# A change to a kernel

A Trainium2 kernel in raw Bass. Each change is traced through the code before it is run; then its result is given, and at the end why.

## The inputs

From the reference program:

~~~python
D_MODEL = 1024
BATCH = 1
SEQ = 1024
DEPTH = 2
GRID_W = 64
CTX_LEN = 256
F32 = jnp.float32
ALPHA = (2.0 * DEPTH) ** 0.25
BETA = (8.0 * DEPTH) ** -0.25
LN_EPS = 1e-5
NORM_EPS = 1e-6
NEG = -1e30
GLA_HEADS = 4
GLA_DK = 64
GLA_DV = 128
GLA_RANK = 16
GLA_TAU = 16.0
GLA_CHUNK = 64
NA_HEADS = 8
NA_DH = 64
NA_KH = 8
NA_KW = 16
ML_HEADS = 4
ML_DQK = 64
ML_DV = 128
ML_CHUNK = 64
SW_HEADS = 8
SW_KV_HEADS = 2
SW_DH = 64
SW_WINDOW = 128
SW_BLOCK = 128
ROPE_BASE = 10000.0
GLA_W = GLA_HEADS * GLA_DV
NA_W = NA_HEADS * NA_DH
ML_W = ML_HEADS * ML_DV
SW_W = SW_HEADS * SW_DH
EVEN_SPLITS = (GLA_HEADS * GLA_DK, GLA_HEADS * GLA_DK, GLA_W, GLA_W, 2 * GLA_RANK, NA_W, NA_W, NA_W, NA_W)
ODD_SPLITS = (ML_HEADS * ML_DQK, ML_HEADS * ML_DQK, ML_W, ML_W, 4 * ML_HEADS, SW_W, SW_KV_HEADS * SW_DH, SW_KV_HEADS * SW_DH, SW_W)
EVEN_IN = sum(EVEN_SPLITS)
ODD_IN = sum(ODD_SPLITS)
EVEN_OUT = GLA_W + NA_W
ODD_OUT = ML_W + SW_W
N_EVEN = (DEPTH + 1) // 2
N_ODD = DEPTH // 2
def setup_inputs(seed: int = 0) -> dict:
    key = jax.random.key(seed)
    ks = jax.random.split(key, 20)
    def nrm(k, shape, scale):
        return jax.random.normal(k, shape, F32) * scale
    ml_base = jnp.stack([jnp.full((ML_HEADS,), -1.0, F32), jnp.linspace(3.0, 6.0, ML_HEADS, dtype=F32)])
    return {
        'x': nrm(ks[0], (BATCH, SEQ, D_MODEL), 1.0),
        'c': nrm(ks[1], (BATCH, D_MODEL), 1.0),
        'ctx': nrm(ks[2], (BATCH, CTX_LEN, D_MODEL), 1.0),
        'c_ctx': nrm(ks[3], (D_MODEL,), 1.0),
        'w_ada': nrm(ks[4], (DEPTH, D_MODEL, 3 * D_MODEL), 0.5 * D_MODEL ** -0.5),
        'b_ada': nrm(ks[5], (DEPTH, 3 * D_MODEL), 0.02),
        'ln_g': 1.0 + nrm(ks[6], (DEPTH, D_MODEL), 0.02),
        'ln_b': nrm(ks[7], (DEPTH, D_MODEL), 0.02),
        'w_in_even': nrm(ks[8], (N_EVEN, D_MODEL, EVEN_IN), D_MODEL ** -0.5),
        'w_out_even': nrm(ks[9], (N_EVEN, EVEN_OUT, D_MODEL), BETA * EVEN_OUT ** -0.5),
        'gla_gate_w': nrm(ks[10], (N_EVEN, 2, GLA_RANK, GLA_HEADS * GLA_DK), GLA_RANK ** -0.5),
        'gla_gate_b': 2.0 + nrm(ks[11], (N_EVEN, 2, GLA_HEADS * GLA_DK), 0.1),
        'gla_norm_g': 1.0 + nrm(ks[12], (N_EVEN, GLA_W), 0.02),
        'na_rpb': nrm(ks[13], (N_EVEN, NA_HEADS, 2 * NA_KH - 1, 2 * NA_KW - 1), 0.1),
        'w_in_odd': nrm(ks[14], (N_ODD, D_MODEL, ODD_IN), D_MODEL ** -0.5),
        'w_out_odd': nrm(ks[15], (N_ODD, ODD_OUT, D_MODEL), BETA * ODD_OUT ** -0.5),
        'ml_gate_b': ml_base[None, None] + nrm(ks[16], (N_ODD, 2, 2, ML_HEADS), 0.1),
        'ml_norm_g': 1.0 + nrm(ks[17], (N_ODD, ML_W), 0.02),
        'sw_sink': nrm(ks[18], (N_ODD, SW_HEADS), 0.5),
    }
def setup_inputs(seed=0):
    import zlib
    import numpy as np
    out = dict(_drawn_inputs(seed))
    spreads = {}
    factors = {'ctx': 3.936,
     'c_ctx': 3.433,
     'b_ada': 6.716,
     'gla_gate_w': 4.282,
     'gla_gate_b': 8.0,
     'gla_norm_g': 38.57,
     'na_rpb': 64.0,
     'ml_norm_g': 60.042,
     'sw_sink': 64.0}
    for name, (base, spread) in spreads.items():
        noise = np.random.default_rng([zlib.crc32(name.encode()), seed]).standard_normal(out[name].shape)
        drawn = base * np.exp(spread * noise) if base else spread * noise
        out[name] = jnp.asarray(drawn.astype(out[name].dtype))
    for name, factor in factors.items():
        out[name] = (out[name] * factor).astype(out[name].dtype)
    return out
~~~

## The kernel

This version passes the check below. Parts that the changes do not touch are left out, as marked.

~~~python
from collections import namedtuple
from contextlib import ExitStack
import numpy as np
import concourse.bass as bass
from concourse import mybir
ALU = mybir.AluOpType
ACT = mybir.ActivationFunctionType
AX_X = mybir.AxisListType.X
F32 = mybir.dt.float32
P = 128
D = 1024
KT = D // P
LAT = 1024
CTX = 256
T = CTX + LAT
# ... lines 16 to 44 left out
VG = 8 * 3 + CT
GATE_ROWS = 64
WBUFS = 5
CHUNKS_ALL = [(0, CTX), (CTX, 512), (CTX + 512, 512)]
# ... lines 49 to 62 left out
TILE_PAIRS = ((("gate", 1, 4), ("gate", 1, 5)), (("sw", 0, "q"), ("sw", 1, "q")), (("gate", 1, 6), ("gate", 1, 7)),
              (("gate", 1, 0), ("gate", 1, 1)), (("sw", 2, "q"), ("sw", 3, "q")), (("gate", 1, 2), ("gate", 1, 3)))
# ... lines 65 to 117 left out
BEHIND = ("rope", "vgather", "gate_sums", "token_parts", "token_last", "tile_sum", "quarter_gated", "quarter_turned")
def interleave(main, filler):
# ... lines 120 to 136 left out
    def both_banks():
        return 0 < done < len(units) and any(x[0] == "pair" and x[3] and x[2] in (6, 4) for x in units[done])
# ... lines 139 to 198 left out
def project(kind, dest, chunks):
    out = []
    for t0, n in chunks:
        bank, stage = Slot(), Slot()
        out += [("mm", kind, dest, t0, n, bank, stage, part) for part in range(4)]
        if dest in ("rq", "kk") and t0 >= CTX:
# ... lines 205 to 209 left out
def values(group, j):
    return project((group, j, "v0"), "vt", [(t0, 2 * P) for t0 in range(0, T, 2 * P)])
# ... lines 212 to 232 left out
    out, at = [], 0
# ... lines 234 to 238 left out
        at = to
# ... lines 240 to 313 left out
    kind = TILE_PAIRS[g][0]
    return kind[0] == "gate" and not early_gate(*kind[1:])
def pair_products(gs, following=None):
    out, behind = [], []
    for n, g in enumerate(gs):
# ... lines 319 to 321 left out
        rows = [[("pair", g, m, part, slot[m], stage.get(m))] for m in PRODUCTS for part in range(2)]
        rows[0] += behind
        name = "quarter_gated" if TILE_PAIRS[g][0][0] == "gate" else "quarter_turned"
        places = {2: 7, 5: 10, 4: 13} if name == "quarter_gated" else {2: 6, 5: 10, 4: 12}
        for m, at in places.items():
# ... lines 327 to 329 left out
        after = gs[n + 1] if n + 1 < len(gs) else following
# ... lines 331 to 344 left out
    out, at, used = [], 0, 0
    for n, e in enumerate(ends):
        out += products[at:e]
        at = e
# ... lines 349 to 355 left out
def cut_after(steps, n):
    at = [i for i, x in enumerate(steps) if x[0] == "pair"][n]
    return steps[:at], steps[at:]
ROW_PARTS = ((0, CTX + 512), (CTX + 512, T))
def make_schedule():
# ... lines 361 to 381 left out
    q, k, v = project(("ml", 0, "q"), "q", CHUNKS_LAT), project(("ml", 0, "k"), "k", CHUNKS_ALL), values("ml", 0)
# ... lines 383 to 387 left out
    q = project(("ml", 1, "q"), "q", CHUNKS_LAT)
# ... lines 389 to 391 left out
    k, v = project(("ml", 1, "k"), "k", CHUNKS_ALL), values("ml", 1)
    vv, kk = project(("sw", 0, "v"), "vv", CHUNKS_ALL), project(("sw", 0, "k"), "kk", CHUNKS_ALL)
    first = k[:4] + v[:8] + k[4:8] + vv[:4] + k[8:] + v[8:] + vv[4:]
    for x in range(4):
        first.insert(12 + 8 * x, ("token_parts", 1, x))
    second = kk + [("tile_sum", 0, x) for x in range(3)]
    early, behind = pair_products((0, 1, 2), 3)
    third = second[-3:] + sum(early, [])
    at = third.index(next(x for x in third if x[0] == "pair" and x[2] == 6))
    third[at:at] = [("token_last", 1, k) for k in range(4)]
# ... lines 402 to 406 left out
    turned = [x[0] for x in three].index("quarter_turned") + 1
# ... lines 408 to 414 left out
        at = last.index(("top", ("att", 1, j, i), unit_of(("att", 1, j, i)), 1)) + 1
# ... lines 416 to 424 left out
    for n, st in enumerate(s):
        if st[0] == "pair":
            last_use[st[4]] = n
    for n, st in enumerate(s):
# ... lines 429 to 443 left out
        at = {"mm": 5, "ada": 3, "ada_turn": 3, "lin_turn": 2, "rows_turn": 2, "gate0": 2, "gate_sums": 2, "gates": 3, "gates_sum": 3, "fast": 5, "pair": 4}.get(st[0])
        if at is not None and st[at] is not None:
            fresh, slot = st[at] not in banks, st[at]
            st[at] = banks.setdefault(st[at], len(banks))
            if fresh:
# ... lines 449 to 453 left out
                if st[0] == "pair":
                    in_use[b] = last_use[slot]
            elif st[0] == "pair":
                BANK_TURN[BANK_OF[st[at]]] = n
        if st[0] in ("mm", "rope"):
            staged = st[2] == "gate" or (st[2] in ("rq", "kk") and st[3] >= CTX)
# ... lines 460 to 462 left out
        if st[0] == "pair" and st[5] is not None:
            st[5] = stages.setdefault(st[5], len(stages))
        if st[0] in ("quarter_gated", "quarter_turned"):
# ... lines 466 to 473 left out
for _s in SCHEDULE:
    for _k in ([("ada", _s[1], _f) for _f in _s[2]] if _s[0] == "ada" else [_s[1]] if _s[0] == "mm" else
               list(TILE_PAIRS[_s[1]]) if _s[0] == "tile_sum" and _s[2] == 0 else
               [("out", _s[1], 2 * _s[3] + (_s[4] == 4), _s[2])] if _s[0] == "fast" and _s[4] in (1, 4) else []):
        if _k not in FIRST and _k != ("lr",) and _k not in PLAN:
            PLAN += [_k, (*_k[:2], "v1")] if _k[2:] == ("v0",) else [_k]
# ... lines 480 to 489 left out
LAST_STAGES = [sorted([s[6] for s in SCHEDULE[:[x[:2] for x in SCHEDULE].index(("fast", l))]
                       if s[0] == "mm" and s[7] == 0 and s[6] is not None]
                      + [s[5] for s in SCHEDULE[:[x[:2] for x in SCHEDULE].index(("fast", l))]
                         if s[0] == "pair" and s[3] == 0 and s[5] is not None])[-2:] for l in range(DEPTH)]
def pair_slot(kind):
    order = [("gla", 0), ("gla", 1), ("na", 0), ("na", 1), ("na", 2), ("na", 3), ("ml", 0), ("ml", 1),
             ("sw", 0), ("sw", 1), ("sw", 2), ("sw", 3)]
    n = order.index(kind[:2])
    return n % 2, (order[n - 2] if n >= 2 else None)
def readers(pair):
    if pair[0] in ("gla", "ml"):
        return [("lin_pe", pair[0] == "ml", pair[1]), ("lin_dve", pair[0] == "ml", pair[1])]
    return [("att_pe", int(pair[0] == "sw"), pair[1])]
def before(uid, n=1):
# ... lines 504 to 527 left out
    def at(self, key):
        name, value = self.known[key] if self.known is not None else ("vector_done", 1)
        return self.sems[name], value
# ... lines 531 to 537 left out
def build(nc, a, known):
    with ExitStack() as stack:
# ... lines 540 to 545 left out
        at, up = c.at, c.up
        hT = sb("hT", [P, KT, T])
        yT = sb("yT", [P, KT, T])
        weights = sb("weights", [P, WBUFS, KT, P])
        pair = sb("pair", [P, 2, 2 * T + VG * P])
# ... lines 551 to 581 left out
        def pq(slot):
            return pair[:, slot, 0:T]
        def pk(slot):
            return pair[:, slot, T:2 * T]
        def pv(slot):
            return pair[:, slot, 2 * T:2 * T + NT * 2 * VW].rearrange("p (t h w) -> p t h w", t=NT, h=2)
        def pg(slot):
            return pair[:, slot, 2 * T:].rearrange("p (c n) -> p c n", n=P)
# ... lines 590 to 593 left out
        def lin_slot(l, p):
            return pair_slot(("ml" if l else "gla", p))[0]
        def att_slot(l, j):
            return pair_slot(("sw" if l else "na", j))[0]
# ... lines 598 to 642 left out
        def lin(at, n=2):
# ... lines 644 to 703 left out
        def raw_tile(l, f):
# ... lines 705 to 708 left out
            return pair[:, slot, o:o + D]
# ... lines 710 to 712 left out
        def token_part(m, k):
# ... lines 714 to 716 left out
            if m == 4 and k == 2:
                ap, k = pair[:, 1, 2 * T + VG * P - HALF:], 0
# ... lines 719 to 723 left out
        def half_at(x):
            return slice(CTX + x * HALF, CTX + (x + 1) * HALF)
        def tile_of(g, x):
            return weights[:, WEIGHT_AT[TILE_PAIRS[g][x]] % WBUFS, :, :]
        def rotated_queries(j):
            return pair[:, 0, 2 * T - CTX:3 * T - CTX] if j == 1 else pq(j % 2)
# ... lines 730 to 732 left out
        def token_sum(l, ps, m):
# ... lines 734 to 739 left out
            elif ps == 0:
                ap = (pair[:, 0, 4 * D:5 * D], pair[:, 1, 4 * D:5 * D], kvT[:, 0:D])[x]
# ... lines 742 to 758 left out
        first_at = ([yT[:, :, :].rearrange("p k t -> p (k t)")[:, x * D:(x + 1) * D] for x in range(8)]
                    + [work[:, x * D:(x + 1) * D] for x in range(4)]
                    + [pair[:, 1, x * D:(x + 1) * D] for x in range(4)])
# ... lines 762 to 784 left out
        def _(sp):
# ... lines 786 to 837 left out
            def gather_values(j):
# ... lines 839 to 847 left out
                sp.dma_start(pg(slot)[:, 24:26, :], a["values"][j, 0:CTX, :].rearrange("(t p) n -> p t n", p=P)).then_inc(
                    *up(f"values_loaded{j % 2}", ("filled", "na", j, "v"), by=16))
# ... lines 850 to 854 left out
            def load_x(k):
                if k < KT:
                    sp.dma_start(hT[:, k, :], a["xT"][k]).then_inc(*up(f"x_loaded{k}", ("x", k), by=16))
# ... lines 858 to 870 left out
            for s in SCHEDULE:
# ... lines 872 to 876 left out
                if s[0] == "mm" and LAST_PRODUCT.get(s[1]) == s:
                    load_weights(WEIGHT_AT[s[1]] + WBUFS + (s[1][2:] == ("v0",)))
                if s[0] == "fast" and s[4] == 1:
                    load_residuals(RESID_AT[(s[1], 2 * s[3] + 1, FAST[s[1]][s[2]][0])] + 3, s[1])
                if s[0] == "pair" and s[2] == 3 and s[3]:
# ... lines 882 to 938 left out
        def _(pe):
# ... lines 940 to 967 left out
            def s_early(k):
                pe.wait_ge(*at(("modulated", k)))
                for n, w in enumerate(("q", "k")):
                    if k == 0:
                        pe.wait_ge(*at(("weight", n)))
                    for t0, m in CHUNKS_ALL:
                        last = nc.tensor.matmul(early_bank(w, t0), weights[:, n, k, :], hT[:, k, t0:t0 + m],
# ... lines 975 to 1019 left out
            def s_mm(kind, dest, t0, n, u, stage, part):
                w = WEIGHT_AT.get(kind)
                src = yT if dest == "out" else hT
                if part == 0:
# ... lines 1024 to 1027 left out
                    if kind[:2] == ("ml", 0):
# ... lines 1029 to 1034 left out
                if dest in ("vt", "vv", "v"):
                    runs = [(x, k) for x in range(n // P) for k in range(KT)]
                    lo, hi = sorted((w % WBUFS, (w + 1) % WBUFS))
                    for x, k in runs[part * len(runs) // 4:(part + 1) * len(runs) // 4]:
                        tokens = hT[:, k, t0 + x * P:t0 + (x + 1) * P]
# ... lines 1040 to 1075 left out
            def s_pair(g, m, part, u, stage):
                one, two = tile_of(g, 0), tile_of(g, 1)
                left = {1: one[:, 0:4], 6: sum_two, 2: one[:, 4:8], 7: two[:, 0:4], 5: sum_one, 4: two[:, 4:8], 3: one[:, 4:8]}[m]
                if part == 0:
# ... lines 1080 to 1084 left out
                    if m == 6:
                        pe.wait_ge(*at(("token_parts", 1, 3)))
# ... lines 1087 to 1091 left out
                    if m == 7:
                        pe.wait_ge(*at(("token_last", 1, 3)))
# ... lines 1094 to 1100 left out
                for k in range(2 * part, 2 * part + 2):
                    if m in (6, 5, 4):
                        right = token_part(m, k)
                    else:
                        right = halves(hT[:, k + (4 if m in (2, 3) else 0), half_at(m in (7, 3))])
                    begins = k == 0 and (m in (1, 6, 7, 5) or (m == 4 and not kept_apart(g)))
                    last = nc.tensor.matmul(to, left[:, k, :], right, start=begins, stop=(k == 3), skip_group_check=True)
                if part:
                    used = {4: 1, 3: 0}.get(m)
                    done(last, ("pair", g, m), *([("weight_used", WEIGHT_AT[TILE_PAIRS[g][used]])] if used is not None else []))
            def s_gates(t0, n, u, stage):
# ... lines 1112 to 1115 left out
                for k in range(KT):
                    rows = slice(32 * (k % 4), 32 * (k % 4) + 32)
                    last = nc.tensor.matmul(PJ[BANK_OF[u]][rows, 0:n], tables[:, GATES_AT + 32 * k:GATES_AT + 32 * (k + 1)],
                                            hT[:, k, t0:t0 + n], start=(k < 4), stop=(k >= 4))
# ... lines 1120 to 1125 left out
            def s_scores(uid, unit):
                _, l, j, i = uid
                if i == 0:
                    for w in (("rq",) if l else ("q", "k")):
                        pe.wait_ge(*at(("filled", "sw" if l else "na", j, w)))
                    if l:
                        pe.wait_ge(*at(("filled", "sw", 0, "kk")))
                        pe.wait_ge(*at(("filled", "sw", 0, "vv")))
# ... lines 1134 to 1174 left out
            def s_pv(uid, unit):
                _, l, j, i = uid
                vals = kvV[:, :, :] if l else pg(att_slot(l, j))
                if l == 0 and i == 0:
                    pe.wait_ge(*at(("filled", "na", j, "v")))
# ... lines 1180 to 1193 left out
            def s_gate0(x, u):
                if x == 0:
                    pe.wait_ge(*at(("filled_lr",)))
                    pe.wait_ge(*at(("loaded", "consts")))
                    for w in ("q", "k"):
                        pe.wait_ge(*at(("filled", "gla", 0, w)))
# ... lines 1200 to 1207 left out
            def s_ml_keys(q):
                p, i = q["p"], q["i"]
                if i == 0:
                    for w in ("q", "k", "v0"):
                        pe.wait_ge(*at(("filled", "ml", p, w)))
# ... lines 1213 to 1269 left out
                        last = nc.tensor.matmul(out_of(1, h, x), buf(q, "at")[:, o:o + P], pv(lin_slot(1, p))[:, t, h, 0:VW],
                                                start=False, stop=True, skip_group_check=True)
# ... lines 1272 to 1306 left out
                            last = nc.tensor.matmul(out_of(l, h, x)[r, :], buf(q, "at")[r, o:o + CHUNK],
                                                    pv(lin_slot(l, p))[r, t, h, 0:P], start=False,
                                                    stop=False, skip_group_check=True)
                done(last, ("inside", l, p, i))
            def s_lin_chunk(q, n):
# ... lines 1312 to 1315 left out
                if n == 0 and i == 0:
                    pe.wait_ge(*at(("filled", "gla", p, "v0")))
# ... lines 1318 to 1364 left out
            part = {"setup": s_setup, "ada": s_ada, "ada_turn": s_ada_turn, "early": s_early,
                    "mm": s_mm, "fast": s_fast, "gates": s_gates, "gates_sum": s_gates_sum, "scores": s_scores,
                    "ptrans": s_ptrans, "pv": s_pv, "gate0": s_gate0, "pair": s_pair,
# ... lines 1368 to 1375 left out
        def _(dve):
            V = nc.vector
            def link(ins, *keys):
                ins.then_inc(*up("vector_done", *keys))
                dve.wait_ge(*c.last("vector_done"))
# ... lines 1381 to 1409 left out
            def s_modulate(k):
                dve.wait_ge(*at(("x", k)))
                for w, (t0, n) in ((1, (0, CTX)), (0, (CTX, LAT))):
                    link(V.tensor_scalar(hT[:, k, t0:t0 + n], hT[:, k, t0:t0 + n], mods[:, 0, 8 + k, w:w + 1],
                                         mods[:, 0, k, w:w + 1], ALU.mult, ALU.add),
                         *([] if w else [("modulated", k)]))
            def s_mm(kind, dest, t0, n, u, stage, part):
# ... lines 1417 to 1419 left out
                if dest == "vt":
# ... lines 1421 to 1424 left out
                    link(V.tensor_copy(value_tiles(kind, t0), two_tiles(u)), ("proj_free", u),
                         *([("filled", *kind)] if t0 + n == T else []))
# ... lines 1427 to 1440 left out
                elif dest == "out":
# ... lines 1442 to 1446 left out
                    link(V.scalar_tensor_tensor(out=hT[:, f, t0:t0 + n], in0=ps, scalar=mods[:, l, 16 + f, w:w + 1],
                                                in1=x_stage[i % 4][:, 0:n], op0=ALU.mult, op1=ALU.add),
                         ("proj_free", u), ("resid_used", i))
                    if f:
                        link(V.tensor_tensor(total(t0, n), hT[:, 0, t0:t0 + n] if f == 1 else total(t0, n),
                                             hT[:, f, t0:t0 + n], ALU.add), ("total", l, f, t0))
            def s_wsum(l, g, x):
# ... lines 1454 to 1457 left out
                elif x == 1:
                    link(V.tensor_tensor(a21, a11, a21, ALU.subtract))
                elif x == 2:
                    link(V.tensor_tensor(a11, a22, a11, ALU.subtract))
                else:
                    link(V.tensor_tensor(a12, a12, a11, ALU.subtract), ("wsum", l, g))
            def s_tsum(l, ps, x):
                t0, n = FAST[l][ps]
                b11, b12, b21, b22 = (yT[:, k:k + 4, t:t + n] for k in (0, 4) for t in (t0, t0 + n))
                t1, t2, t4 = (token_sum(l, ps, m) for m in (5, 6, 4))
                if x == 0:
                    if l == 0:
                        dve.wait_ge(*at(("att_pe", 0, 3)))
                    link(V.tensor_tensor(t1, b12, b11, ALU.subtract))
                elif x == 1:
                    link(V.tensor_tensor(t2, b22, t1, ALU.subtract))
                elif x == 2:
                    link(V.tensor_tensor(b12, b22, b12, ALU.subtract))
                else:
                    link(V.tensor_tensor(t4, b21, t2, ALU.subtract), ("tsum", l, ps))
            def s_fast(l, ps, g, m, u):
# ... lines 1479 to 1491 left out
                def total_of(f):
                    link(V.tensor_tensor(total(t0, 2 * n), hT[:, 0, t0:t0 + 2 * n] if f == 1 else total(t0, 2 * n),
                                         hT[:, f, t0:t0 + 2 * n], ALU.add),
# ... lines 1495 to 1505 left out
                elif m == 7:
# ... lines 1507 to 1509 left out
                    add(hT[:, f2, t0 + n:t0 + 2 * n], u3, f2, 1, res22)
                elif m == 2:
                    add(hT[:, f1, t0:t0 + n], ps_, f1, 0, res11, ("proj_free", u))
                elif m == 3:
                    add(hT[:, f1, t0 + n:t0 + 2 * n], ps_, f1, 1, res12, ("proj_free", u), ("resid_used", r1))
                    if g:
                        total_of(f1)
                elif m == 4:
                    add(hT[:, f2, t0:t0 + n], ps_, f2, 0, res21, ("proj_free", u), ("resid_used", r2))
                    total_of(f2)
            def s_rope(kind, dest, t0, n, u, stage):
                dve.wait_ge(*at(("staged", stage)))
                if kind == ("sw", 0, "k") and t0 == CTX:
                    dve.wait_ge(*at(("tables",)))
                st = vstage[:, stage % 2, 0:n]
                if dest == "kk":
                    dst, key = kvT[:, t0:t0 + n], ("filled", "sw", 0, "kk")
                else:
                    slot, prev = pair_slot(kind)
                    for r in readers(prev) if t0 == CTX else []:
                        dve.wait_ge(*at(r))
                    dst, key = pq(slot)[:, t0:t0 + n], ("filled", "sw", kind[1], "rq")
                lo = t0 - CTX
                link(V.stream_shuffle(dst, st, [(r + 16) % 32 for r in range(32)]))
                link(V.tensor_tensor(dst, dst, tables[:, LAT + lo:LAT + lo + n], ALU.mult))
                link(V.tensor_tensor(st, st, tables[:, lo:lo + n], ALU.mult))
                link(V.tensor_tensor(dst, dst, st, ALU.add), ("stage_used", stage), *([key] if t0 + n == T else []))
            def rotate(kind, t0, n, st, stage, scale):
                dst, lo = rotated_queries(kind[1])[:, t0:t0 + n], t0 - CTX
                link(V.stream_shuffle(dst, st, [(r + 16) % 32 for r in range(32)]))
                link(V.scalar_tensor_tensor(out=dst, in0=dst, scalar=scale, in1=tables[:, LAT + lo:LAT + lo + n],
                                            op0=ALU.mult, op1=ALU.mult))
                link(V.scalar_tensor_tensor(out=st, in0=st, scalar=scale, in1=tables[:, lo:lo + n],
                                            op0=ALU.mult, op1=ALU.mult))
                link(V.tensor_tensor(dst, dst, st, ALU.add), ("stage_used", stage), ("rotated", *kind, t0),
                     *([("filled", "sw", kind[1], "rq")] if (t0 + n == T) != bool(kind[1] % 2) else []))
            def s_pair(g, m, part, u, stage):
                if not part:
                    return
                ps = PJ[BANK_OF[u]][:, 0:HALF]
                if m == 1:
                    return
                dve.wait_ge(*at(("pair", g, m)))
                if m == 6:
                    dve.wait_ge(*at(("first_copied", g)))
                    link(V.tensor_tensor(upper, ps, upper, ALU.add), ("proj_free", u))
                    return
                if m == 7:
                    link(V.tensor_tensor(lower, ps, upper, ALU.add), *([("third_made", g)] if kept_apart(g) else [("proj_free", u)]))
                    return
                tile, half = QUARTER_OF[m]
                kind, t0 = TILE_PAIRS[g][tile], CTX + half * HALF
                other = upper if m == 3 or (m == 4 and kept_apart(g)) else lower
                free = [("quarter", g, m)] + ([("proj_free", u)] if m != 5 else [])
                if kind[0] == "sw":
                    if m != 2:
                        dve.wait_ge(*at(("stage_used", stage - 2)))
                        link(V.tensor_tensor(vstage[:, stage % 2, 0:HALF], ps, other, ALU.add), *free)
                elif not kept_apart(g):
                    y = yT[:, kind[2], half_at(half)]
                    if m == 2:
                        link(V.tensor_copy(y, ps), *free)
                    else:
                        link(V.tensor_tensor(y, ps, other, ALU.add), *free)
                elif m == 2:
                    y = yT[:, kind[2], half_at(half)]
                    dve.wait_ge(*at(("y_turned", kind[1], kind[2])))
                    dve.wait_ge(*at(("exp_read", g, 2)))
# ... lines 1578 to 1583 stand in the diff
                if kind[1] < 2:
                    for r in readers(("ml", 0)):
                        dve.wait_ge(*at(r))
                else:
                    dve.wait_ge(*at(("att_pe", 1, 0)))
                    for r in readers(("ml", 1)):
                        dve.wait_ge(*at(r))
                if m == 2:
                    dve.wait_ge(*at(("staged", stage)))
                rotate(kind, CTX + half * HALF, HALF, vstage[:, stage % 2, 0:HALF], stage, QSCALE)
            def s_quarter_gated(g, m, stage):
                tile, half = QUARTER_OF[m]
                _, l, f = TILE_PAIRS[g][tile]
                if not kept_apart(g):
                    return
                t0 = CTX + half * HALF
                e, y = vstage[:, stage % 2, 0:HALF], yT[:, f, half_at(half)]
                dve.wait_ge(*at(("staged", stage)))
                if m != 2:
                    dve.wait_ge(*at(("y_turned", l, f)))
                    link(V.tensor_tensor(y, y, upper if m == 3 else lower, ALU.mult))
                link(V.tensor_tensor(y, y, e, ALU.mult), ("gated", l, f, t0), ("stage_used", stage), ("gated_quarter", g, m))
            def s_top(uid, unit, hh):
                _, l, j, i = uid
                st = stat[:, number(uid) % 4, :]
                dve.wait_ge(*at(("scores", uid)))
                lo, n = unit_cols(unit)
                if before(uid, 3):
                    dve.wait_ge(*at(("turned", before(uid, 3), turned_by(before(uid, 3), hh))))
                if l == 0 and i == 0:
                    dve.wait_ge(*at(("bias", j, hh)))
                table = (const("band") if l or unit.box is None else
                         tables[:, hh * BIAS:(hh + 1) * BIAS])[:, unit.bias:unit.bias + n]
                least = col("sink_neg", j + 4 * hh) if l else HIGHEST
                link(V.tensor_tensor_reduce(prob(uid, hh)[:, 0:n], score_bank[hh][:, lo:lo + n], table, -1.0,
                                            least, ALU.add, ALU.min, st[:, hh:hh + 1]),
                     ("softmax_max", uid, hh), *([("softmax_dve", uid)] if hh else []))
            def s_recip(uid, unit):
                st = stat[:, number(uid) % 4, :]
                dve.wait_ge(*at(("softmax_act", uid, 1)))
                if uid[1]:
                    link(V.tensor_tensor(st[:, 2:4], st[:, 2:4], st[:, 4:6], ALU.add))
                link(V.reciprocal(st[:, 6:8], st[:, 2:4]), ("recip", uid))
            def s_ptrans(uid, unit, g):
                _, l, j, i = uid
                if g % 2:
                    dve.wait_ge(*at(("turned", uid, g)))
                    if before(uid, 2):
                        dve.wait_ge(*at(("pv", before(uid, 2))))
                    n = len(turn_groups(unit)[g]) * P
                    link(V.tensor_copy(prob_t[i % 2][:, 512 * g:512 * g + n], TP[1][:, 0:n]), ("pt", uid, g))
            def s_pv(uid, unit):
                _, l, j, i = uid
                dve.wait_ge(*at(("pv", uid)))
                if l:
                    dve.wait_ge(*at(("sums_gated", uid)))
                at_col = 2 * len(unit.chunks) * P
# ... lines 1641 to 1645 left out
            def s_gate_sums(x, u):
# ... lines 1647 to 1650 left out
                link(V.scalar_tensor_tensor(out=g, in0=gate_bank(x, u), scalar=0.0,
                                            in1=gate_temp[x % 2][:, 0:n], op0=ALU.min, op1=ALU.subtract), ("g", x),
# ... lines 1653 to 1681 left out
                link(V.tensor_tensor(two(buf(q, "at")), attended(), two(weigh(q)), ALU.mult), ("attend_done", 1, p, i))
# ... lines 1683 to 1694 left out
            def s_lin_mul(q):
# ... lines 1696 to 1708 left out
                if l == 0:
                    if i == 0:
                        for w in ("q", "k"):
                            dve.wait_ge(*at(("filled", "gla", p, w)))
# ... lines 1713 to 1734 left out
                link(V.tensor_tensor(two(buf(q, "at")), of_two(2), by_heads(q, "mask"), ALU.mult), ("attend_done", l, p, i))
# ... lines 1736 to 1796 left out
            def s_rows(part):
# ... lines 1798 to 1810 left out
                link(V.scalar_tensor_tensor(out=R[1][:, lo:hi], in0=R[1][:, lo:hi], scalar=0.0, in1=R[2][:, lo:hi],
                                            op0=ALU.min, op1=ALU.subtract))
# ... lines 1813 to 1832 left out
                link(V.tensor_tensor(R[0], R[0], R[2], ALU.subtract))
                u = rows2[:, 0, :]
                uc = u.rearrange("p (c n) -> p c n", n=P)
                link(V.tensor_tensor(u, R[2], R[3], ALU.subtract))
                m = rowm[:, :].unsqueeze(2).broadcast_to([GATE_ROWS, n, P])
                link(V.tensor_tensor(rows2[:, 1, :].rearrange("p (c n) -> p c n", n=P), uc, m, ALU.add))
                for r, e in ((f, P - 1), (b, 0)):
                    ul = uc[r, :, e:e + 1].broadcast_to([32, n, P])
                    link(V.tensor_tensor(C[6][r, :, :], C[0][r, :, :], ul, ALU.add), *([("rows_dve",)] if e == 0 else []))
            def s_centre(l, ci, f):
                t0, n = NORMS[l][ci]
                if f == 0:
                    dve.wait_ge(*at(("sum", l, t0)))
                    link(V.tensor_scalar(mean_neg[:, 0:n], sum_bank(t0)[:, 0:n], -1.0 / D, None, ALU.mult))
                if tail(l, ci):
                    if f % 2 == 0:
                        h = hT[:, f:f + 2, t0:t0 + n]
                        link(V.tensor_tensor(h, h, mean_neg[:, 0:n].unsqueeze(1).broadcast_to([P, 2, n]), ALU.add),
                             ("centred", l, ci, f), ("centred", l, ci, f + 1))
                    return
                h = hT[:, f, t0:t0 + n]
                link(V.tensor_tensor(h, h, mean_neg[:, 0:n], ALU.add), ("centred", l, ci, f))
                if f >= 2:
                    add_square(l, ci, f - 1)
            def add_square(l, ci, f):
                if tail(l, ci):
                    return
                t0, n = NORMS[l][ci]
                dve.wait_ge(*at(("square", l, ci, f)))
                link(V.tensor_tensor(total(t0, n), total(t0, n), sq_stage[f % 2][:, 0:n], ALU.add),
                     ("square_used", l, ci, f))
            def s_square_sum(l, ci):
                add_square(l, ci, KT - 1)
            def s_scale(l, ci, f):
                t0, n = NORMS[l][ci]
                dve.wait_ge(*at(("rstd", l, ci)))
                if tail(l, ci):
                    if f % 2 == 0:
                        h = hT[:, f:f + 2, t0:t0 + n]
                        link(V.tensor_tensor(h, h, rstd[:, 0:n].unsqueeze(1).broadcast_to([P, 2, n]), ALU.mult),
                             ("scaled", l, ci, f), ("scaled", l, ci, f + 1))
                    for g in range(TAIL_ACT, KT) if f == KT - 1 else ():
                        link(V.tensor_scalar(yT[:, g, t0:t0 + n], hT[:, g, t0:t0 + n], col("ln_g", 8 + g), col("ln_b", 8 + g),
                                             ALU.mult, ALU.add), ("x_after", l, ci, g))
                    return
                h = hT[:, f, t0:t0 + n]
                if l:
                    link(V.scalar_tensor_tensor(out=h, in0=h, scalar=col("ln_g", 8 + f), in1=rstd[:, 0:n], op0=ALU.mult,
                                                op1=ALU.mult), ("scaled", l, ci, f))
                else:
                    link(V.tensor_tensor(yT[:, f, t0:t0 + n], h, rstd[:, 0:n], ALU.mult), ("scaled", l, ci, f))
            def s_blend():
                scale, shift = mods[:, 1, 8:16, :], mods[:, 1, 0:8, :]
                g, b = (col(x, 0, KT).unsqueeze(2).broadcast_to([P, KT, 2]) for x in ("ln_g", "ln_b"))
                link(V.tensor_tensor(blend[:, 0, :, :], scale, g, ALU.mult))
                link(V.tensor_tensor(blend[:, 1, :, :], scale, b, ALU.mult))
                link(V.tensor_tensor(blend[:, 1, :, :], blend[:, 1, :, :], shift, ALU.add), ("blend",))
            def s_next(ci, f):
                t0, n = NORMS[0][ci]
                dve.wait_ge(*at(("h1_made", ci, f)))
                y = yT[:, f, t0:t0 + n]
# ... lines 1894 to 1900 stand in the diff
                    "lin_attend": s_lin_attend, "lin_keys": s_lin_keys, "lin_chunk": s_lin_chunk, "lin_out": s_lin_out, "lin_norm": s_lin_norm, "rows": s_rows,
                    "centre": s_centre, "square_sum": s_square_sum, "scale": s_scale, "blend": s_blend, "next": s_next}
            for s in SCHEDULE:
                if s[0] in part:
                    part[s[0]](*s[1:])
        @block.scalar
        def _(act):
            def link(ins, *keys):
                ins.then_inc(*up("scalar_done", *keys))
                act.wait_ge(*c.last("scalar_done"))
            def run(out, in_, func, keys=(), **kw):
                link(nc.scalar.activation(out, in_, func, **kw), *keys)
            def s_setup():
                nc.scalar.preload_act_table_set("natural_log_exp_and_others")
                act.wait_ge(*at(("loaded", "cols")))
                run(rstat[:, :], col("cond", 0, 16), ACT.Exp, [("cond_exp",)], scale=-1.0)
            def s_gates(t0, n, u, stage):
                act.wait_ge(*at(("proj", u)))
                act.wait_ge(*at(("stage_used", stage - 2)))
                run(vstage[:, stage % 2, 0:n], PJ[BANK_OF[u]][:, 0:n], ACT.Copy, [("staged", stage), ("proj_free", u)])
            def s_gates_sum(t0, n, u, stage):
                act.wait_ge(*at(("proj", u)))
                for ci in norms_of(t0, n):
                    act.wait_ge(*at(("first_spill", ci)))
                for k in range(2):
                    r = slice(k * GATE_ROWS, (k + 1) * GATE_ROWS)
                    run(yT[0:GATE_ROWS, k, t0:t0 + n], PJ[BANK_OF[u]][r, 0:n], ACT.Identity,
                        [("proj_free", u), ("gates_filled", t0 + n)] if k else [],
                        bias=cols[r, COLS["gate_b"][0]:COLS["gate_b"][0] + 1])
            def s_early_copy():
                def copy(w, t0, n, keys=()):
                    run((pq if w == "q" else pk)(0)[:, t0:t0 + n], early_bank(w, t0), ACT.Copy, keys,
                        scale=QSCALE if w == "q" else 1.0)
                act.wait_ge(*at(("early", "q")))
                for t0, n in CHUNKS_LAT:
                    copy("q", t0, n)
                act.wait_ge(*at(("early", "k")))
                copy("q", 0, CTX, [("filled", "gla", 0, "q")])
                for t0, n in CHUNKS_ALL:
                    copy("k", t0, n, [("filled", "gla", 0, "k")] if t0 + n == T else [])
            def s_mm(kind, dest, t0, n, u, stage, part):
                if part != 3:
                    return
                ps = PJ[BANK_OF[u]][:, 0:n]
                if dest == "out":
                    return
                if dest == "vt":
                    return
                act.wait_ge(*at(("proj", u)))
                if stage is not None:
                    if stage >= 2:
                        act.wait_ge(*at(("stage_used", stage - 2)))
                    else:
                        act.wait_ge(*at(("weight_used", "lr")))
                    st = vstage[:, stage % 2, 0:n]
                    if dest == "gate":
                        run(st, ps, ACT.Exp, [("gate_read", stage)], scale=-1.0)
# ... lines 1958 to 1974 left out
                elif dest == "vv":
                    act.wait_ge(*at(("sum", 0, LAST)))
                    run(kvV[:, t0 // P:(t0 + n) // P, :], ps.rearrange("p (t n) -> p t n", n=P), ACT.Copy,
                        [("proj_free", u)] + ([("filled", "sw", 0, "vv")] if t0 + n == T else []))
                elif dest == "kk":
                    act.wait_ge(*at(("lin_pe", False, 1)))
                    run(kvT[:, t0:t0 + n], ps, ACT.Copy, [("proj_free", u)])
                else:
# ... lines 1983 to 1988 left out
                    scaled = dest == ("k" if kind[0] == "ml" else "q")
                    run(dst, ps, ACT.Copy, [("proj_free", u)] + ([("filled", *kind)] if t0 + n == T else []),
                        scale=QSCALE if scaled else 1.0)
            def s_pair(g, m, part, u, stage):
# ... lines 1993 to 1995 left out
                if m == 1:
                    act.wait_ge(*at(("pair", g, 1)))
# ... lines 1998 to 2002 left out
                if kind[0] == "sw" and m != 2:
# ... lines 2004 to 2006 left out
                if kind[0] == "sw":
                    act.wait_ge(*at(("pair", g, 2)))
                    run(e, ps, ACT.Copy, [("staged", stage), ("proj_free", u)])
                    return
                if not kept_apart(g):
                    act.wait_ge(*at(("quarter", g, m)))
                    src = yT[:, kind[2], half_at(QUARTER_OF[m][1])]
                elif m == 2:
                    act.wait_ge(*at(("pair", g, 2)))
# ... lines 2016 to 2126 left out
            def s_centre(l, ci, f):
                t0, n = NORMS[l][ci]
                act.wait_ge(*at(("centred", l, ci, f)))
                if tail(l, ci):
                    if f % 2 == 0:
                        run(tail_squares[:, f:f + 2, 0:n], hT[:, f:f + 2, t0:t0 + n], ACT.Square,
# ... lines 2133 to 2136 left out
                run(sq_stage[f % 2][:, 0:n] if f else total(t0, n), hT[:, f, t0:t0 + n], ACT.Square, [("square", l, ci, f)])
            def s_rstd(l, ci):
                n = NORMS[l][ci][1]
                act.wait_ge(*at(("square_sum", l, ci)))
                run(rstd[:, 0:n], square_bank(ci)[:, 0:n], ACT.Ln, scale=1.0 / D, bias=col("eps", 0))
                run(rstd[:, 0:n], rstd[:, 0:n], ACT.Exp, [("rstd", l, ci)], scale=-0.5)
            def s_scale(l, ci, f):
                t0, n = NORMS[l][ci]
                act.wait_ge(*at(("scaled", l, ci, f)))
                if l == 0:
                    parts = [(1, 0, CTX), (0, CTX, n)] if t0 == 0 else [(0, t0, t0 + n)]
                    for w, lo, hi in parts:
                        run(hT[:, f, lo:hi], yT[:, f, lo:hi], ACT.Identity,
                            ([("h1_made", ci, f)] + ([("h1", ci)] if f == KT - 1 else [])) if w == 0 else [],
                            scale=blend[:, 0, f, w:w + 1], bias=blend[:, 1, f, w:w + 1])
                    return
                if tail(l, ci) and f >= TAIL_ACT:
                    return
                scale = {"scale": col("ln_g", l * 8 + f)} if tail(l, ci) else {}
                run(yT[:, f, t0:t0 + n], hT[:, f, t0:t0 + n], ACT.Identity, [("x_after", l, ci, f)],
                    bias=col("ln_b", l * 8 + f), **scale)
            part = {"setup": s_setup, "early_copy": s_early_copy, "mm": s_mm, "fast": s_fast, "pair": s_pair, "gates": s_gates, "gates_sum": s_gates_sum, "exp": s_exp, "ptrans": s_ptrans,
                    "gate0": s_gate0, "lin_scale": s_lin_scale, "ml_mask": s_ml_mask, "lin_square": s_lin_square, "lin_turn": s_lin_turn,
                    "rows": s_rows, "rows_exp": s_rows_exp, "rows_turn": s_rows_turn,
                    "centre": s_centre, "rstd": s_rstd, "scale": s_scale}
            for s in SCHEDULE:
                if s[0] in part:
                    part[s[0]](*s[1:])
        @block.gpsimd
        def _(pool):
            def s_ptrans(uid, unit, g):
                if uid[1] and g == len(turn_groups(unit)) - 1:
                    _, l, j, i = uid
                    t0 = max(x[0] for x in CHUNKS_LAT if x[0] <= unit.t * P)
                    pool.wait_ge(*at(("pt", uid, g)))
                    pool.wait_ge(*at(("gate_early", 4 + j, t0)))
                    at_col = 2 * len(unit.chunks) * P
                    sums = prob_t[i % 2][:, at_col:at_col + P]
                    pool.tensor_tensor(sums, sums, unit_tokens(yT[:, 4 + j, :], unit), ALU.mult).then_inc(
                        *up("pool_done", ("sums_gated", uid)))
            def s_recip(uid, unit):
                pool.wait_ge(*at(("recip", uid)))
                if before(uid, 2):
                    two_back = before(uid, 2)
                    pool.wait_ge(*at(("turned", two_back, len(turn_groups(unit_of(two_back))) - 1)))
                sums = stat[:, number(uid) % 4, 6:8].unsqueeze(2).broadcast_to([P, 2, DH])
                pool.tensor_copy(sums_wide[uid[3] % 2].rearrange("p (h n) -> p h n", h=2), sums).then_inc(
                    *up("pool_done", ("sums_wide", uid)))
            def linked(ins, *keys):
                ins.then_inc(*up("pool_done", *keys))
                pool.wait_ge(*c.last("pool_done"))
            def s_token_parts(l, k):
                if k == 0:
                    pool.wait_ge(*at(("rows_turned", NT - 2)))
                    pool.wait_ge(*at(("gates_filled", T)))
                    for ci in range(len(NORMS[0])):
                        pool.wait_ge(*at(("h1", ci)))
                b11, b12, b21, b22 = (halves(hT[:, f, half_at(x)]) for f in (k, k + 4) for x in range(2))
# ... lines 2195 to 2205 stand in the diff
                if x == 0:
                    pool.wait_ge(*at(("weight", WEIGHT_AT[TILE_PAIRS[g][1]])))
                    if g:
                        pool.wait_ge(*at(("pair", g - 1, 5)))
                    else:
                        pool.wait_ge(*at(("rows_stored",)))
                    linked(pool.tensor_tensor(sum_one, a21, a22, ALU.add), ("tile_sum", g, 0))
                elif x == 1:
                    pool.wait_ge(*at(("weight", WEIGHT_AT[TILE_PAIRS[g][0]])))
                    linked(pool.tensor_tensor(a21, a11, a21, ALU.subtract), ("tile_sum", g, 1))
                elif x == 2:
                    if g:
                        pool.wait_ge(*at(("pair", g - 1, 6)))
                    linked(pool.tensor_tensor(sum_two, sum_one, a11, ALU.subtract), ("tile_sum", g, 2))
                else:
                    pool.wait_ge(*at(("pair", g, 2)))
                    linked(pool.tensor_tensor(a12, a12, sum_two, ALU.subtract), ("tile_sum", g, 3))
            def s_quarter_gated(g, m, stage):
                tile, half = QUARTER_OF[m]
                f = TILE_PAIRS[g][tile][2]
                if kept_apart(g):
                    return
                e, y = vstage[:, stage % 2, 0:HALF], yT[:, f, half_at(half)]
# ... lines 2229 to 2235 stand in the diff
    return c.new
def constants():
    i = np.arange(P)
    s, t = i[:, None], i[None, :]
    near, far = s % CHUNK <= t[:, 0:CHUNK], s % CHUNK >= t[:, 0:CHUNK]
    parts = {
        "ident": np.eye(P), "ones": np.ones((P, P)),
        "reset": np.broadcast_to(np.arange(512) % CHUNK > 0, (P, 512)) * 1.0,
        "mask": np.concatenate([near, far, near], 1) * 1.0,
        "add": np.where(np.concatenate([s <= t, s >= t, s <= t], 1), 0.0, NEG),
        "band": np.concatenate([np.zeros((P, CTX)), np.where(t >= s, 0.0, NEG), np.zeros((P, P)),
                                np.where(t <= s, 0.0, NEG), np.zeros((P, CTX))], 1),
    }
    out = np.zeros((P, CONST_W), np.float32)
    for name, (o, n) in CONST.items():
        out[:, o:o + n] = parts[name]
    return out
def layer1_tables(w_odd):
    out = np.zeros((P, TABLES_W), np.float32)
    out[:, GATES_AT:GATES_AT + 32 * KT].reshape(P, KT, 32)[:, :, 0:16] = \
        w_odd[:, 1536:1552].reshape(KT, P, 16).transpose(1, 0, 2)
    for g in range(4):
        for r in range(16):
            out[32 * g + r, GATES_SUM_AT + (0, 64, 32, 96)[r // 4] + r % 4] = 1.0
    nf = DH // 4
    freqs = (np.float32(10000.0) ** (-np.arange(nf, dtype=np.float32) / np.float32(nf))).astype(np.float32)
    pos = np.arange(LAT)
    for r in range(P):
        where = (pos // GRID_W if r % DH < DH // 2 else pos % GRID_W).astype(np.float32)
        ang = (where * freqs[r % 16]).astype(np.float32)
        out[r, 0:LAT] = np.cos(ang)
        out[r, LAT:2 * LAT] = -np.sin(ang) if r % 32 < 16 else np.sin(ang)
    return out
def weight_tiles(w):
    we, wo_e, wod, wo_o, wa = w["w_in_even"][0], w["w_out_even"][0], w["w_in_odd"][0], w["w_out_odd"][0], w["w_ada"]
    order = np.concatenate([np.r_[j * DH:(j + 1) * DH, (4 + j) * DH:(5 + j) * DH] for j in range(4)])
    wo_o = np.concatenate([wo_o[:512], wo_o[512:][order]])
    def spread(src, starts, width):
        out = np.zeros((D, P), np.float32)
        for to, fr in starts:
            out[:, to:to + width] = src[:, fr:fr + width]
        return out
    def columns(kind):
        k = kind[0]
        if k == "ada":
            return wa[kind[1]][:, kind[2] * P:(kind[2] + 1) * P]
        if k == "lr":
            return spread(we, [(0, 1536), (16, 1552)], 16)
        if k in ("gla", "ml"):
            src, p = (we if k == "gla" else wod), kind[1]
            o = {"q": p * P, "k": 256 + p * P, "v0": 512 + 256 * p, "v1": 640 + 256 * p}[kind[2]]
            return src[:, o:o + P]
        if k == "na":
            o = {"q": 1568, "k": 2080, "v": 2592}[kind[2]] + kind[1] * P
            return we[:, o:o + P]
        if k == "sw":
            if kind[2] == "q":
# ... lines 2293 to 2365 left out
~~~

## The check

Each version is built for the chip and then run in the instruction-level simulator with its race detector on. The run must end, and the outputs must be finite and agree with the reference within bounds. A version can fail by a data race, a semaphore race, a deadlock, NaN or inf, wrong values, a read of memory that it has not written, or a refusal by the build. The simulator fills memory that was never written with NaN and refuses most reads of bytes that still belong to an earlier tile. The race detector takes semaphore waits and drains, with what follows from them, as order. Queue order serves between TensorE's matmuls and transposes, except in the row-tile case below; on another engine it does not order a compute instruction's write after an earlier compute instruction's read, whatever the distance. It also counts as data races, when nothing orders them, two engines on one PSUM bank and 32-partition quadrant, reads included; two matmuls from different row tiles of one tiling mode into one bank and quadrant; and two Pool instructions in which different Q7 cores both read or both write the same 16 partitions, the cores being counted from each operand's start partition. A wait on an engine's compute instruction covers its earlier compute instructions. Most reads of SBUF or PSUM bytes last written under another tensor's name are refused, padding included.

## Change 1, to the kernel above

~~~diff
--- before.py
+++ after.py
@@ -1578,6 +1578,11 @@
                     link(V.tensor_tensor(y, y, ps, ALU.mult), *free)
                 else:
                     link(V.tensor_tensor(upper if m == 3 else lower, ps, other, ALU.add), *free)
+            def s_token_last(l, k):
+                for kind in (("ml", 1, "q"), ("ml", 1, "k"), ("sw", 0, "kk"), ("ml", 1, "v0"), ("sw", 0, "vv")):
+                    dve.wait_ge(*at(("filled", *kind)))
+                b12, b22 = (hT[:, f, half_at(1)] for f in (k, k + 4))
+                link(V.tensor_tensor(b12, b22, b12, ALU.subtract), ("token_last", l, k))
             def s_quarter_turned(g, m, stage):
                 tile, half = QUARTER_OF[m]
                 kind = TILE_PAIRS[g][tile]
@@ -1894,7 +1899,7 @@
                 link(V.tensor_scalar(y, y, col("ln_g", f), col("ln_b", f), ALU.mult, ALU.add), ("x_after", 0, ci, f))
             part = {"setup": s_setup, "ada": s_ada, "ada_turn": s_ada_turn,
                     "modulate": s_modulate, "mm": s_mm, "fast": s_fast, "wsum": s_wsum, "tsum": s_tsum,
-                    "pair": s_pair, "quarter_gated": s_quarter_gated, "quarter_turned": s_quarter_turned,
+                    "pair": s_pair, "token_last": s_token_last, "quarter_gated": s_quarter_gated, "quarter_turned": s_quarter_turned,
                     "rope": s_rope, "top": s_top, "recip": s_recip, "ptrans": s_ptrans, "pv": s_pv,
                     "gate_sums": s_gate_sums, "lin_scale": s_lin_scale, "lin_mul": s_lin_mul, "ml_keys": s_ml_keys,
                     "ml_mask": s_ml_mask, "ml_attend": s_ml_attend, "ml_update": s_ml_update,
@@ -2195,11 +2200,6 @@
                 linked(pool.tensor_tensor(token_part(5, k), b12, b11, ALU.subtract))
                 linked(pool.tensor_tensor(token_part(6, k), b22, token_part(5, k), ALU.subtract))
                 linked(pool.tensor_tensor(token_part(4, k), b21, token_part(6, k), ALU.subtract), ("token_parts", l, k))
-            def s_token_last(l, k):
-                for kind in (("ml", 1, "q"), ("ml", 1, "k"), ("sw", 0, "kk"), ("ml", 1, "v0"), ("sw", 0, "vv")):
-                    pool.wait_ge(*at(("filled", *kind)))
-                b12, b22 = (hT[:, f, half_at(1)] for f in (k, k + 4))
-                linked(pool.tensor_tensor(b12, b22, b12, ALU.subtract), ("token_last", l, k))
             def s_tile_sum(g, x):
                 one, two = tile_of(g, 0), tile_of(g, 1)
                 a11, a12, a21, a22 = one[:, 0:4], one[:, 4:8], two[:, 0:4], two[:, 4:8]
@@ -2229,7 +2229,7 @@
                 pool.wait_ge(*at(("staged", stage)))
                 linked(pool.tensor_tensor(y, y, e, ALU.mult), ("gate_early", f, CTX + half * HALF), ("stage_used", stage))
             part = {"ptrans": s_ptrans, "recip": s_recip, "tile_sum": s_tile_sum, "token_parts": s_token_parts,
-                    "token_last": s_token_last, "quarter_gated": s_quarter_gated}
+                    "quarter_gated": s_quarter_gated}
             for s in SCHEDULE:
                 if s[0] in part:
                     part[s[0]](*s[1:])
~~~

### Trace

1. The diff, by hunk.
   - Hunk 1 adds `s_token_last(l, k)` to the Vector block. It waits on five `filled` keys, writes `b12 = hT[:, k, half_at(1)]` from `b22 - b12`, and gives `("token_last", l, k)` through `link`, so on `vector_done`.
   - Hunk 2 registers it in the Vector `part`.
   - Hunk 3 removes the Pool function, which incremented `pool_done` through `linked`.
   - Hunk 4 removes its Pool registration. No buffer, bank or shape changes.

2. Operands. `half_at(1)` is `slice(256 + 512, 256 + 1024)`, columns 768 to 1280. For k=0 the write is to hT[:, 0, 768:1280] and the other read is hT[:, 4, 768:1280]; for k=1, tiles 1 and 5; for k=3, tiles 3 and 7. All are 128 partitions of fp32 in SBUF from partition 0. The in-place output has the same pattern as its second input. Vector takes this form legally.

3. Does the consumer still get its signal? PE has `if m == 7: pe.wait_ge(*at(("token_last", 1, 3)))`. `at` gives semaphore and value by key, and the new key lies on `vector_done`. The fourth call is last, and each `link` waits for its own completion, so k=0..3 are all covered. The consumer side holds.

4. Can Vector wait for something that it does itself later? `("filled", "ml", 1, "v0")` comes from Vector's own `s_mm` for "vt", and `("filled", "sw", 0, "kk")` from its `s_rope`. The steps are inserted in `third` before the first pair with m == 6. `third` starts with `second[-3:]`, the three tile sums, after `kk`. The q, k and vv fills are ScalarE work from the earlier lists. Most of lines 402-424, which can rearrange steps, are left out; nothing printed places a fill after token_last, so no cycle shows.

5. Does any PE read of the old b12 survive? The projections read hT and end in the five fills, whose waits stayed with the function. The gates products come before them on PE. Products m=7 and m=3 read half 1: m=7 takes tiles 0..3, which token_last rewrites, after its wait; m=3 takes tiles 4..7, which are not written. That side closes.

6. Who else reads b12? Pool's `s_token_parts(1, k)` has `linked(pool.tensor_tensor(token_part(5, k), b12, b11, ALU.subtract))`, with b12 the same hT[:, k, 768:1280]. Before the change, token_last stood behind it on Pool, and `linked` waits on `pool_done` after each instruction. That closed the write after read. On Vector this order must come from a semaphore.

7. Do the five waits carry it? Take x=0: `first.insert(12, ("token_parts", 1, 0))`, then 20, 28 and 36 for x=1, 2, 3. These are Pool steps among PE projections; a position in the schedule orders nothing between engines. The q, k and vv fills come from ScalarE after PE's `proj`; v0 comes from Vector's copy; kk from rope after `staged`, itself after `proj`. In the printed lines none of these chains waits on `token_parts`. ScalarE's extra waits are `("sum", 0, LAST)` and `("lin_pe", False, 1)`, both of layer 0.

8. Is there an indirect route through PE? Its wait `pe.wait_ge(*at(("token_parts", 1, 3)))` stands under `if m == 6`. Vector's token_last steps come before the first m=6 pair, and Vector's m=1 branch returns without a wait. Waiting on PE's earlier projections therefore does not cover Pool's reads. Pool's `tile_sum` follows token_parts, yet no printed Vector wait before token_last takes a `tile_sum` key or any `pool_done` value; `sums_gated` belongs to the later layer-1 attention.

9. First, middle and last trips: k=0 leaves the Pool read of tile 0 and the Vector write of tile 0 unordered; k=2 does the same for tile 2; k=3 is the closest in time, since token_parts 3 is inserted last. Tiles 4..7 are only read by both, so b22 is harmless. The Trainium skill's overview calls the engines independent processors that synchronize only through semaphores, and unsynced access to the same memory a hazard.

10. Could hidden lines restore the order? Lines 1024-1027, 1029-1034, 1417-1419, 1080-1084, 1087-1091 and 1094-1100 are left out. Some wait there might depend on Pool, but no printed evidence says so.

11. Weighing: operands, signal and schedule order hold. The in-place write of b12 has lost its order after Pool's reads for all four k. The detector judges by waits, so elapsed time does not help. The forecast is a data race on hT columns 768 to 1280 between Pool's token_parts reads and Vector's token_last writes.

Verdict before the run: it fails with a data race (chance of passing: 10 in 100).

### Result

The version failed with a data race.

~~~text
RaceCondition: Single-core race (core 0)
WRITE(hT) without proper synchronization with prior op READ(hT) which is Pool instruction #46, but this WRITE is only synchronized with Pool instructions through #44.
Prior Instruction I-16670 :  PL TensorTensor wait:S[scalar_done]>=639 out=[dt.float32@yT_set:[[10240, 128], [1280, 2], [1, 256]]] in=[dt.float32@hT_set+768:[[10240, 128], [1, 512]], dt.float32@hT_set+256:[[10240, 128], [1, 512]]] op=AluOpType.subtract  update:S[pool_done]++1
Current Instruction I-11622 : DVE TensorTensor wait:S[scalar_done]>=710 out=[dt.float32@hT_set+768:[[10240, 128], [1, 512]]] in=[dt.float32@hT_set+5888:[[10240, 128], [1, 512]], dt.float32@hT_set+768:[[10240, 128], [1, 512]]] op=AluOpType.subtract  update:S[vector_done]++1
~~~

## Trying a fix

Steps 6 to 9 found this fault. The message's READ is Pool #46, `b12 - b11` over hT+768 and hT+256, so k=0 of `s_token_parts`; the WRITE is Vector's in-place hT+768, ordered only through Pool #44. Each k needs a wait on its own `("token_parts", l, k)`.

~~~diff
--- before.py
+++ after.py
@@ -1580,4 +1580,5 @@
                     link(V.tensor_tensor(upper if m == 3 else lower, ps, other, ALU.add), *free)
             def s_token_last(l, k):
+                dve.wait_ge(*at(("token_parts", l, k)))
                 for kind in (("ml", 1, "q"), ("ml", 1, "k"), ("sw", 0, "kk"), ("ml", 1, "v0"), ("sw", 0, "vv")):
                     dve.wait_ge(*at(("filled", *kind)))
~~~

The key is given on Pool's third instruction for each k, and a wait on it covers the earlier read of `b12`. It also passes on Pool's waits on `gates_filled` and `h1`. A cycle is unlikely, since `token_parts` is placed in `first`, well before `token_last`. The remaining risk is a later Pool write that leaned on the five `filled` waits which left Pool, perhaps in a left-out line. That risk looks small. Chance of passing: 88 in 100.

The patched version passed the check.

The pass confirms that the wait orders all four writes in the simulator; the patched version was not run on a chip. The patch cures the fault and keeps the subtraction on Vector, which now cannot begin a k until Pool's three subtractions for it are complete. That is slightly more than needed, because `b12` is read by the first of them alone. Nor does each k strictly need its own key, as the try says: a wait before k=0 on a later `pool_done` value, such as that of `("token_parts", 1, 3)`, would order all four reads too. The Pool write that the forecast feared in a left-out line did not fail the check.

## Why change 1 failed

The rule is from the check's description: only semaphore waits or drains, with what follows from them, order a write on one engine after a read on another. Before the change, `linked` made Pool wait for each instruction's completion, so the in-place write followed the read.

The Trainium skill's overview says engines synchronize only through semaphores and calls unsynced access to the same memory a real hazard. A chip could therefore compute token sums from overwritten tokens; whether timing would expose it was not run.

The trace in hindsight. The forecast was right. Steps 6 to 8 decided it: the old order came from `linked`, and neither the fills nor PE replaced it.

For staged chunks such as kk from CTX on, ScalarE's printed code waits on `("stage_used", stage - 2)`, which step 7 does not list. Its conclusion stands.

Step 5's "The gates products come before them on PE" rested on left-out schedule lines. Step 10 left hidden waits open; the message settles that they did not reach the read. It prints the k=0 pair only; the races for k=1 to 3 follow from the same lines but were not shown by a run. The patched version ran to its end, so the cycle that step 4 considered is absent there.

To carry over. When a write moves to another engine, list the accesses to its bytes that the old engine's own waits ordered before it, and look on the new engine for a wait or drain that covers each of them, directly or through what follows from other waits.
